# A change to a kernel

A Trainium2 kernel in Tile. Each change is traced through the code before it is run; then its result is given, and at the end why.

## The inputs

From the reference program:

~~~python
D_MODEL = 1024
BATCH = 1
SEQ = 512
DEPTH = 1
DEC_BATCH = 8
DEC_SEQ = 1
PAST_LEN = 4096
PAGE_SIZE = 128
RET_DK = 256
RET_HEADS = D_MODEL // 256
RET_DV = 2 * RET_DK
RET_QK = RET_HEADS * RET_DK
RET_V = RET_HEADS * RET_DV
RET_CHUNK = 128
ROPE_BASE = 10000.0
GM_GROUPS = 4
GM_WIDTH = D_MODEL
GM_CG = GM_WIDTH // GM_GROUPS
GM_CHUNK = 128
D_FF = ((8 * D_MODEL // 3 + 255) // 256) * 256
EPS = 1e-6
D_IN = 2 * RET_QK + 2 * RET_V + 2 * GM_WIDTH + 2 * D_MODEL
SPLIT_IDX = (
    RET_QK,
    2 * RET_QK,
    2 * RET_QK + RET_V,
    2 * RET_QK + 2 * RET_V,
    2 * RET_QK + 2 * RET_V + GM_WIDTH,
    2 * RET_QK + 2 * RET_V + 2 * GM_WIDTH,
    2 * RET_QK + 2 * RET_V + 2 * GM_WIDTH + D_MODEL,
)
kernel_name = "retention_gmlp_hybrid_step"
_drawn_inputs = setup_inputs
def setup_inputs(seed: int = 0) -> dict:
    key = jax.random.key(seed)
    ks = jax.random.split(key, 20)
    nrm = lambda k, shape, s: jax.random.normal(k, shape, jnp.float32) * s
    return {
        "x_prompt": nrm(ks[0], (BATCH, SEQ, D_MODEL), 1.0),
        "x_sample": nrm(ks[1], (DEC_BATCH, DEC_SEQ, D_MODEL), 1.0),
        "state_ret": nrm(ks[2], (DEPTH, DEC_BATCH, RET_HEADS, RET_DK, RET_DV), 0.5),
        "norm_mix_g": 1.0 + nrm(ks[3], (DEPTH, D_MODEL), 0.05),
        "w_in": nrm(ks[4], (DEPTH, D_MODEL, D_IN), D_MODEL ** -0.5),
        "w_ret_o": nrm(ks[5], (DEPTH, RET_V, D_MODEL), RET_V ** -0.5),
        "gm_ln_g": 1.0 + nrm(ks[6], (DEPTH, GM_WIDTH), 0.05),
        "gm_ln_b": nrm(ks[7], (DEPTH, GM_WIDTH), 0.02),
        "gm_ws": nrm(ks[8], (DEPTH, GM_GROUPS, GM_CHUNK, GM_CHUNK), GM_CHUNK ** -0.5),
        "gm_bs": 1.0 + nrm(ks[9], (DEPTH, GM_GROUPS, GM_CHUNK), 0.1),
        "w_gm_o": nrm(ks[10], (DEPTH, GM_WIDTH, D_MODEL), GM_WIDTH ** -0.5),
        "w_o": nrm(ks[11], (DEPTH, D_MODEL, D_MODEL), D_MODEL ** -0.5),
        "norm_ffn_g": 1.0 + nrm(ks[12], (DEPTH, D_MODEL), 0.05),
        "w_ffn_in": nrm(ks[13], (DEPTH, D_MODEL, 2 * D_FF), D_MODEL ** -0.5),
        "w_ffn_down": nrm(ks[14], (DEPTH, D_FF, D_MODEL), D_FF ** -0.5),
        "norm_final_g": 1.0 + nrm(ks[15], (D_MODEL,), 0.05),
    }
def setup_inputs(seed=0):
    import zlib
    import numpy as np
    out = dict(_drawn_inputs(seed))
    spreads = {}
    factors = {'gm_ln_b': 2.874}
    for name, (base, spread) in spreads.items():
        noise = np.random.default_rng([zlib.crc32(name.encode()), seed]).standard_normal(out[name].shape)
        drawn = base * np.exp(spread * noise) if base else spread * noise
        out[name] = __import__('jax').numpy.asarray(drawn.astype(out[name].dtype))
    for name, factor in factors.items():
        out[name] = (out[name] * factor).astype(out[name].dtype)
    return out
~~~

## The kernel

This version passes the check below.

~~~python
from contextlib import ExitStack, nullcontext
import concourse.bass as bass
import concourse.tile as tile
from concourse import mybir
from concourse._compat import with_exitstack
F32 = mybir.dt.float32
F32R = mybir.dt.float32r
I32 = mybir.dt.int32
AF = mybir.ActivationFunctionType
ALU = mybir.AluOpType
P = 128
D = 1024
KT = D // P
NP = 512
NS = 8
T = NP + NS
HT = T // 2
H = 4
DK = 256
DV = 512
NC = 4
G = 4
NF = 2816 // P
PAST = 4096
EPS = 1e-6
NBIG = 24
NACT = 10
NTMP = 5
NWARM = 16
def halves(ap):
    return ap.rearrange("p (a b) -> p a b", a=2)
@with_exitstack
def step_kernel(ctx: ExitStack, tc: tile.TileContext, io):
    nc = tc.nc
    const = ctx.enter_context(tc.tile_pool(name="const", bufs=1))
    wp = ctx.enter_context(tc.tile_pool(name="wp", bufs=2))
    wpools = {"wraw": [wp] * 3, "whi": [wp] * 2, "wlo": [wp] * 2}
    wturn = dict.fromkeys(wpools, 0)
    big = ctx.enter_context(tc.tile_pool(name="big", bufs=NBIG))
    tmp = ctx.enter_context(tc.tile_pool(name="tmp", bufs=NTMP))
    small = ctx.enter_context(tc.tile_pool(name="small", bufs=3))
    dram = ctx.enter_context(tc.tile_pool(name="dram", bufs=1, space=bass.MemoryType.DRAM))
    psm = ctx.enter_context(tc.tile_pool(name="psm", bufs=2, space=bass.MemoryType.PSUM))
    psa = ctx.enter_context(tc.tile_pool(name="psa", bufs=4, space=bass.MemoryType.PSUM))
    def ttile(name):
        return tmp.tile([P, T], F32, name=name, tag="tmp")
    def pair(name):
        return big.tile([P, 2, T], F32R, name=name, tag="big")
    def wide(name, dt=F32):
        return big.tile([P, 2, T], dt, name=name, tag="big")
    def flat(t):
        return t.rearrange("p a b -> p (a b)")[:, 0:D]
    def acc_psum(name):
        return psm.tile([P, 2, 512], F32, name=name, tag="mm")
    def aux(name):
        return psa.tile([P, 512], F32, name=name, tag="aux")
    def ev(ps):
        return ps[:, :, 0:HT]
    def wtile(kind, dt=F32R):
        pools = wpools[kind]
        pool = pools[wturn[kind] % len(pools)]
        wturn[kind] += 1
        return pool.tile([P, 8 * P], dt, name=kind, tag=kind, bufs=pools.count(pool))
    def split(hi, lo, src, hi_eng=None, lo_eng=None):
        if hi_eng is None:
            nc.scalar.copy(out=hi, in_=src)
        else:
            hi_eng.tensor_copy(out=hi, in_=src)
        (lo_eng or nc.vector).tensor_tensor(out=lo, in0=src, in1=hi.bitcast(F32), op=ALU.subtract)
    def weights(src, n, cuts=()):
        raw, hi, lo = wtile("wraw", F32), wtile("whi"), wtile("wlo")
        at = [0, *cuts, n]
        for a, b in zip(at, at[1:]):
            sl = slice(a * P, b * P)
            nc.sync.dma_start(out=raw[:, sl], in_=src[:, sl])
            split(hi[:, sl], lo[:, sl], raw[:, sl])
        return hi, lo
    def product(ps, w, at, x, first, last, fs=(0, 1)):
        sl = slice(at * P, (at + 1) * P)
        wh, wl = w[0][:, sl], w[1][:, sl]
        for n, (a, k) in enumerate(((wh, 0), (wh, 1), (wl, 0))):
            for f in fs:
                nc.tensor.matmul(
                    (ps[f] if isinstance(ps, list) else ps[:, f])[:, 0:HT], a, x[:, k, f * HT : (f + 1) * HT],
                    start=first and n == 0, stop=last and n == 2,
                )
    def small_rsqrt(v, n, parts=P):
        i0 = small.tile([P, 16], I32, name="rs_i0")[:parts, 0:n]
        y = small.tile([P, 16], I32, name="rs_y")[:parts, 0:n]
        t = small.tile([P, 16], F32, name="rs_t")[:parts, 0:n]
        nc.vector.tensor_scalar(out=i0, in0=v.bitcast(I32), scalar1=1, scalar2=None, op0=ALU.logical_shift_right)
        nc.vector.tensor_scalar(out=y, in0=i0, scalar1=-1.0, scalar2=float(0x5F3759DF), op0=ALU.mult, op1=ALU.add)
        y = y.bitcast(F32)
        for _ in range(3):
            nc.vector.scalar_tensor_tensor(out=t, in0=y, scalar=-0.5, in1=y, op0=ALU.mult, op1=ALU.mult)
            nc.vector.tensor_tensor(out=t, in0=t, in1=v, op=ALU.mult)
            nc.vector.scalar_tensor_tensor(out=y, in0=t, scalar=1.5, in1=y, op0=ALU.add, op1=ALU.mult)
        return y
    def stile(name, dt=F32):
        return tmp.tile([P, T], dt, name=name, tag="stat", bufs=4)
    def rsqrt_table(after):
        one = small.tile([P, 1], F32, name="one", bufs=1)
        nc.scalar.activation(out=one, in_=after[:, 0:1], func=AF.Abs_reciprocal_sqrt)
    def newton_rstd(out, ps, scale, n):
        y, v, t = (stile(f"rr_{x}")[:, 0:n] for x in "yvt")
        nc.vector.tensor_scalar(out=v, in0=ps, scalar1=scale, scalar2=EPS, op0=ALU.mult, op1=ALU.add)
        nc.scalar.activation(out=y, in_=v, func=AF.Abs_reciprocal_sqrt)
        nc.vector.scalar_tensor_tensor(out=t, in0=y, scalar=-0.5, in1=y, op0=ALU.mult, op1=ALU.mult)
        nc.vector.tensor_tensor(out=t, in0=t, in1=v, op=ALU.mult)
        nc.vector.scalar_tensor_tensor(out=out, in0=t, scalar=1.5, in1=y, op0=ALU.add, op1=ALU.mult)
    def row_rstd(out, ps, width):
        y, v, t = (stile(f"rr_{x}") for x in "yvt")
        for f in range(2):
            nc.vector.tensor_scalar(
                out=v[:, f * HT : (f + 1) * HT], in0=ps[f][:, 0:HT], scalar1=1.0 / width, scalar2=EPS,
                op0=ALU.mult, op1=ALU.add,
            )
        root = nc.scalar.activation(out=y, in_=v, func=AF.Abs_reciprocal_sqrt)
        nc.vector.scalar_tensor_tensor(out=t, in0=y, scalar=-0.5, in1=y, op0=ALU.mult, op1=ALU.mult)
        nc.vector.tensor_tensor(out=t, in0=t, in1=v, op=ALU.mult)
        nc.vector.scalar_tensor_tensor(out=out, in0=t, scalar=1.5, in1=y, op0=ALU.add, op1=ALU.mult)
        return root
    def add_square(acc, src, first, add=None):
        q = acc if first else stile("sqr")
        nc.scalar.activation(out=q, in_=src, func=AF.Square)
        if not first:
            (add or nc.gpsimd).tensor_tensor(out=acc, in0=acc, in1=q, op=ALU.add)
    def row_sums(acc):
        pr = [stile(f"sq{x}", F32R) for x in "hl"]
        split(pr[0], pr[1], acc)
        out = []
        for f in range(2):
            ps = aux("ps_ss")
            for k in range(2):
                nc.tensor.matmul(
                    ps[:, 0:HT], ones_r, pr[k][:, f * HT : (f + 1) * HT], start=k == 0, stop=k == 1
                )
            out.append(ps)
        return out
    def scaled_split(pr, src, g):
        nc.scalar.activation(out=pr[:, 0, :], in_=src, func=AF.Copy, scale=g)
        nc.vector.scalar_tensor_tensor(
            out=pr[:, 1, :], in0=src, scalar=g, in1=pr[:, 0, :].bitcast(F32), op0=ALU.mult, op1=ALU.subtract
        )
    ones_r = const.tile([P, P], F32R, name="ones_r")
    nc.vector.memset(ones_r.bitcast(F32), 1.0)
    ones_f = const.tile([P, P], F32, name="ones_f")
    nc.vector.memset(ones_f, 1.0)
    gains = const.tile([P, 3, KT], F32, name="gains")
    nc.gpsimd.dma_start(out=gains, in_=io["gains"])
    def load(name, shape, src):
        t = pa.tile(shape, F32, name=name)
        nc.sync.dma_start(out=t, in_=src)
        return t
    rstd = const.tile([P, T], F32, name="rstd")
    sq = const.tile([P, T], F32, name="sq")
    ident = const.tile([P, P], F32, name="ident")
    first = ExitStack()
    pa = first.enter_context(tc.tile_pool(name="pa", bufs=1))
    dec = first.enter_context(tc.tile_pool(name="dec", bufs=1))
    xg = []
    xs = []
    def x_load(kt):
        xs.append(ttile("xt") if kt < 4 else pa.tile([P, T], F32, name="xt", tag="rope", bufs=4))
        nc.sync.dma_start(out=xs[kt], in_=io["xT"][kt * P : (kt + 1) * P, :])
    def x_split(kt):
        xg.append(pair(f"xg{kt}"))
        scaled_split(xg[kt], xs[kt], gains[:, 0, kt : kt + 1])
    def z_tile(m, name, w=None):
        w = w or weights(io["w_in"][m], KT)
        ps = acc_psum(name)
        for kt in range(KT):
            product(ps, w, kt, xg[kt], kt == 0, kt == KT - 1)
        return ps
    warm = ttile("warm")[:, 0:HT].bitcast(F32R)
    nc.vector.memset(warm.bitcast(F32), 1.0)
    ps = aux("ps_warm")
    for _ in range(NWARM):
        nc.tensor.matmul(ps[:, 0:HT], ones_r, warm, start=True, stop=True)
    rsqrt_table(ones_f)
    x_load(0)
    w_first = [weights(io["w_in"][0], KT, (2, 4))]
    x_split(0)
    x_load(1)
    x_load(2)
    x_split(1)
    x_split(2)
    w_first.append(weights(io["w_in"][1], KT, (4,)))
    for kt in range(3, KT):
        x_load(kt)
        x_split(kt)
    for kt in range(KT):
        add_square(sq, xs[kt], kt == 0)
    cos_r = load("cos_r", [P, T], io["cos"])
    sin_r = load("sin_r", [P, T], io["sin"])
    nc.sync.dma_start(out=ident, in_=io["ident"])
    kdec = load("kdec", [P, NC * H], io["kdec"])
    def first_stats():
        row_rstd(rstd, row_sums(sq), D)
        nc.vector.tensor_tensor(out=cos_r, in0=cos_r, in1=rstd, op=ALU.mult)
        nc.vector.tensor_tensor(out=sin_r, in0=sin_r, in1=rstd, op=ALU.mult)
    scratch = [dram.tile([NS, 4, P], F32, name=f"qks{h}") for h in range(H)]
    br = []
    def unscaled(base, name):
        raw = wide(f"{name}raw")
        for i in range(2):
            ps = z_tile(base + i, f"{name}{i}", w_first and w_first.pop(0))
            nc.scalar.copy(out=halves(raw[:, i, :]), in_=ev(ps))
        return raw
    def rotated(base, name, raw=None):
        def turns(i, src):
            c, s = (pa.tile([P, T], F32, name=f"r{x}", tag="rope", bufs=4) for x in "cs")
            nc.vector.tensor_tensor(out=halves(c), in0=src, in1=halves(cos_r), op=ALU.mult)
            nc.vector.tensor_tensor(out=halves(s), in0=src, in1=halves(sin_r), op=ALU.mult)
            return c, s
        if raw is not None:
            (a, c), (b, d) = (turns(i, halves(raw[:, i, :])) for i in range(2))
        else:
            (a, c), (b, d) = (turns(i, ev(z_tile(base + i, f"{name}{i}"))) for i in range(2))
        out = wide(f"{name}f")
        nc.gpsimd.tensor_tensor(out=out[:, 0, :], in0=a, in1=d, op=ALU.subtract)
        nc.gpsimd.tensor_tensor(out=out[:, 1, :], in0=c, in1=b, op=ALU.add)
        return out
    def gate_out(h, gated):
        for m2 in range(KT // 2):
            w = weights(io["w_ret_o"][h, m2], 8)
            for s in range(2):
                ps = acc_psum("ps_ro")
                for j in range(NC):
                    product(ps, w, 4 * s + j, gated[j], j == 0, j == NC - 1)
                if h == 0:
                    if s == 0:
                        br.append(wide(f"br{m2}"))
                    nc.scalar.copy(out=halves(br[m2][:, s, :]), in_=ev(ps))
                else:
                    dst = halves(br[m2][:, s, :])
                    nc.vector.tensor_tensor(out=dst, in0=ev(ps), in1=dst, op=ALU.add)
    def head(h, prev, dec):
        gamma = 1.0 - 2.0 ** (-5 - h)
        q_raw = k_raw = None
        if h == 0:
            q_raw = unscaled(0, "q")
            k_raw = unscaled(8, "k")
            first_stats()
        qf = rotated(2 * h, "q", q_raw)
        qh, ql = wide("qh", F32R), wide("ql", F32R)
        split(qh[:, :, 0:NP], ql[:, :, 0:NP], qf[:, :, 0:NP])
        qks = small.tile([P, 4, NS], F32, name="qks", bufs=2)
        nc.vector.tensor_copy(out=qks[:, 0:2, :], in_=qf[:, :, NP:T])
        if prev is not None:
            prev.stats()
        kf = rotated(8 + 2 * h, "k", k_raw)
        kh, kl = wide("kh", F32R), wide("kl", F32R)
        split(kh[:, :, 0:NP], kl[:, :, 0:NP], kf[:, :, 0:NP])
        nc.vector.tensor_scalar(
            out=qks[:, 2:4, :], in0=kf[:, :, NP:T], scalar1=DK**-0.5, scalar2=None, op0=ALU.mult
        )
        dtab = pa.tile([P, NP], F32, name="dtab")
        nc.sync.dma_start(out=dtab, in_=io["dec"][h])
        kth, ktl = wide("kth", F32R), wide("ktl", F32R)
        def keys_by_token():
            for c2 in range(2):
                ps = aux("ps_kt")
                for cc in range(2):
                    c = 2 * c2 + cc
                    for d in range(2):
                        nc.tensor.transpose(
                            out=ps[:, cc * DK + d * P : cc * DK + (d + 1) * P],
                            in_=kf[:, d, c * P : (c + 1) * P], identity=ident,
                        )
                for cc in range(2):
                    c = 2 * c2 + cc
                    src = ps[:, cc * DK : (cc + 1) * DK]
                    dst = slice(cc * DK, (cc + 1) * DK)
                    g = kdec[:, h * NC + c : h * NC + c + 1]
                    nc.scalar.activation(out=kth[:, c2, dst], in_=src, func=AF.Copy, scale=g)
                    nc.vector.scalar_tensor_tensor(
                        out=ktl[:, c2, dst], in0=src, scalar=g, in1=kth[:, c2, dst].bitcast(F32),
                        op0=ALU.mult, op1=ALU.subtract,
                    )
        sch = wide("sch", F32R), wide("sch2", F32R)
        scl = wide("scl", F32R), wide("scl2", F32R)
        def score(s, k):
            return (sch, scl)[k][s // 2][:, s % 2, 0 : NP - s * P]
        def scores(s):
            n = NP - s * P
            ps = aux("ps_sc")
            i = 0
            for d in range(2):
                for a, b in ((kh, qh), (kh, ql), (kl, qh)):
                    nc.tensor.matmul(
                        ps[:, 0:n], a[:, d, s * P : (s + 1) * P], b[:, d, s * P : NP], start=i == 0, stop=i == 5
                    )
                    i += 1
            st = ttile("sct")
            nc.vector.tensor_tensor(out=st[:, 0:n], in0=ps[:, 0:n], in1=dtab[:, 0:n], op=ALU.mult)
            split(score(s, 0), score(s, 1), st[:, 0:n])
        vt = [wide(f"vt{i}", F32R) for i in range(4)]
        vs = small.tile([P, NC, NS], F32, name="vs", bufs=2)
        def vtile(c, k):
            return vt[2 * (c // 2) + k][:, c % 2, 0:DV]
        def value(j):
            pv = z_tile(16 + 4 * h + j, "ps_v")
            vf = ttile("vf")
            nc.vector.tensor_tensor(out=halves(vf), in0=ev(pv), in1=halves(rstd), op=ALU.mult)
            nc.vector.tensor_copy(out=vs[:, j, :], in_=vf[:, NP:T])
            return vf
        def value_by_token(j, vf):
            ps = aux("ps_vt")
            for c in range(NC):
                nc.tensor.transpose(out=ps[:, c * P : (c + 1) * P], in_=vf[:, c * P : (c + 1) * P], identity=ident)
            for c2 in range(2):
                src = ps[:, c2 * 256 : (c2 + 1) * 256].rearrange("p (a b) -> p a b", a=2)
                hi = vt[2 * c2][:, :, j * P : (j + 1) * P]
                lo = vt[2 * c2 + 1][:, :, j * P : (j + 1) * P]
                split(hi, lo, src)
        if prev is not None:
            gated = prev.gated()
        v0 = value(0)
        v1 = value(1)
        if prev is not None:
            gate_out(h - 1, gated)
        keys_by_token()
        ps = aux("ps_qk")
        nc.tensor.matmul(ps[0 : 4 * NS, 0:P], qks.rearrange("p j b -> p (j b)"), ident, start=True, stop=True)
        row = small.tile([4 * NS, P], F32, name="row", bufs=2)
        nc.scalar.copy(out=row, in_=ps[0 : 4 * NS, 0:P])
        nc.gpsimd.dma_start(out=scratch[h].rearrange("b j c -> j b c"), in_=row)
        value_by_token(0, v0)
        scores(0)
        scores(1)
        v2 = value(2)
        value_by_token(1, v1)
        scores(2)
        scores(3)
        v3 = value(3)
        value_by_token(2, v2)
        gts = []
        def gate(j):
            pg = z_tile(32 + 4 * h + j, "ps_g")
            if j % 2 == 0:
                gts.append(wide("gt"))
            g = gts[-1][:, j % 2, :]
            nc.vector.tensor_tensor(out=halves(g), in0=ev(pg), in1=halves(rstd), op=ALU.mult)
            nc.scalar.activation(out=g, in_=g, func=AF.Silu)
            return g
        os_ = small.tile([P, NC, NS], F32, name="os_", bufs=2)
        qkb = []
        def sample(b):
            S = dec.tile([P, NC, DK], F32, name="S", bufs=3)
            nc.sync.dma_start(out=S, in_=io["st"][b, h].rearrange("p (j d) -> p j d", j=NC))
            if b % 2 == 0:
                qkb.append(dec.tile([P, 2, 2, DK], F32, name="qkb", bufs=2))
                nc.gpsimd.dma_start(
                    out=qkb[-1], in_=scratch[h][b : b + 2].rearrange("b (a e) c -> b a (e c)", a=2).partition_broadcast(P)
                )
            qb, kb = (qkb[-1][:, b % 2, i, :] for i in range(2))
            kv = dec.tile([P, NC, DK], F32, name="kv", bufs=2)
            for j in range(NC):
                nc.scalar.activation(out=kv[:, j, :], in_=kb, func=AF.Copy, scale=vs[:, j, b : b + 1])
            nc.vector.scalar_tensor_tensor(out=S, in0=S, scalar=gamma, in1=kv, op0=ALU.mult, op1=ALU.add)
            nc.gpsimd.dma_start(out=io["rss"][b, h].rearrange("p (j d) -> p j d", j=NC), in_=S)
            for j in range(NC):
                junk = dec.tile([P, DK], F32, name="junk", bufs=1)
                nc.vector.scalar_tensor_tensor(
                    out=junk, in0=S[:, j, :], scalar=1.0, in1=qb, op0=ALU.mult, op1=ALU.mult,
                    accum_out=os_[:, j, b : b + 1],
                )
        of = [wide("of0"), wide("of1")]
        def output(j):
            ps = aux("ps_o")
            i = 0
            for s in range(NC):
                for k, l in ((0, 0), (0, 1), (1, 0)):
                    nc.tensor.matmul(
                        ps[:, s * P : NP], vtile(s, l)[:, j * P : (j + 1) * P], score(s, k),
                        start=i == 0, stop=i == 11,
                    )
                    i += 1
            nc.scalar.copy(out=of[j // 2][:, j % 2, 0:NP], in_=ps)
        def last_state():
            sf = wide("sf")
            for d in range(2):
                ps = aux("ps_s")
                i = 0
                for c in range(NC):
                    ksl = slice((c % 2) * DK + d * P, (c % 2) * DK + (d + 1) * P)
                    for a, l in ((kth, 0), (kth, 1), (ktl, 0)):
                        nc.tensor.matmul(ps, a[:, c // 2, ksl], vtile(c, l), start=i == 0, stop=i == 11)
                        i += 1
                nc.scalar.copy(out=sf[:, d, 0:DV], in_=ps)
            nc.gpsimd.dma_start(out=io["rsp"][h].rearrange("(a p) v -> p a v", p=P), in_=sf[:, :, 0:DV])
        gt = [gate(0)]
        value_by_token(3, v3)
        for b in range(2):
            sample(b)
        output(0)
        output(1)
        gt.append(gate(1))
        for b in range(2, 4):
            sample(b)
        output(2)
        output(3)
        gt.append(gate(2))
        for b in range(4, 6):
            sample(b)
        gt.append(gate(3))
        rsqrt_table(gt[3])
        for b in range(6, 8):
            sample(b)
        last_state()
        for i in range(2):
            nc.vector.tensor_copy(out=of[i][:, :, NP:T], in_=os_[:, 2 * i : 2 * i + 2, :])
        class Gating:
            def stats(self, pool=True):
                s = stile("oss")
                nc.scalar.activation(out=s, in_=of[0][:, 0, :], func=AF.Square)
                for j in range(1, NC):
                    q = stile("osq")
                    nc.scalar.activation(out=q, in_=of[j // 2][:, j % 2, :], func=AF.Square)
                    nc.vector.tensor_tensor(out=s, in0=s, in1=q, op=ALU.add)
                self.ro = stile("ro")
                self.root = row_rstd(self.ro, row_sums(s), DV)
                self.times = None if pool else nc.vector
                if pool:
                    for j in range(NC):
                        self.product(nc.gpsimd, j)
            def product(self, eng, j):
                eng.tensor_tensor(out=gt[j], in0=gt[j], in1=of[j // 2][:, j % 2, :], op=ALU.mult)
            def gated(self):
                out = []
                for j in range(NC):
                    if self.times:
                        self.product(self.times, j)
                    nc.vector.tensor_tensor(out=gt[j], in0=gt[j], in1=self.ro, op=ALU.mult)
                    pr = pair(f"gated{j}")
                    split(pr[:, 0, :], pr[:, 1, :], gt[j])
                    out.append(pr)
                return out
        return Gating()
    gating = None
    for h in range(H):
        gating = head(h, gating, dec)
    first.close()
    wq = ctx.enter_context(tc.tile_pool(name="wq", bufs=2))
    for k in wpools:
        wpools[k] = wpools[k] + [wq] * 2
    def sig_gate(m, name, out):
        pa = z_tile(m, name)
        nc.vector.tensor_tensor(out=halves(out), in0=ev(pa), in1=halves(rstd), op=ALU.mult)
        nc.scalar.activation(out=out, in_=out, func=AF.Sigmoid)
    def gmlp(gp):
        gvt = [flat(wide(f"gvt{c}")) for c in range(NC)]
        gvs = gp.tile([NS, D], F32, name="gvs")
        for j in range(KT):
            pv = z_tile(56 + j, "ps_gv")
            if j == 0:
                gating.stats(pool=False)
            t = ttile("gvf")
            nc.vector.tensor_tensor(out=halves(t), in0=ev(pv), in1=halves(rstd), op=ALU.mult)
            with tc.issue_after(gating.root.ins) if j == 0 else nullcontext():
                nc.scalar.activation(out=t, in_=t, func=AF.Gelu_apprx_tanh)
            ps = aux("ps_gvt")
            for c in range(NC):
                nc.tensor.transpose(out=ps[:, c * P : (c + 1) * P], in_=t[:, c * P : (c + 1) * P], identity=ident)
            ps2 = aux("ps_gvs")
            nc.tensor.matmul(ps2[0:NS, 0:P], t[:, NP:T], ident, start=True, stop=True)
            for c in range(NC):
                eng = nc.scalar.copy if c % 2 else nc.vector.tensor_copy
                eng(out=gvt[c][:, j * P : (j + 1) * P], in_=ps[:, c * P : (c + 1) * P])
            nc.scalar.copy(out=gvs[:, j * P : (j + 1) * P], in_=ps2[0:NS, 0:P])
            if j == 2:
                gated = gating.gated()
            if j == 4:
                gate_out(H - 1, gated)
        def bload(name, shape, src):
            t = gp.tile(shape, F32, name=name)
            nc.sync.dma_start(out=t, in_=src.partition_broadcast(P))
            return t
        bst = ttile("bst")[:, 0 : G * P]
        nc.sync.dma_start(out=bst, in_=io["bs"].partition_broadcast(P))
        ws00 = bload("ws00", [P, 2 * G], io["ws00"])
        lngb = gp.tile([P, 2, KT], F32, name="lngb")
        nc.sync.dma_start(out=lngb, in_=io["lngb"])
        lnr = gp.tile([NS, 2, D], F32, name="lnr")
        nc.sync.dma_start(out=lnr, in_=io["lnr"].partition_broadcast(NS))
        wst = gp.tile([P, G, P], F32, name="wst")
        nc.sync.dma_start(out=wst, in_=io["wsT"])
        nc.gpsimd.affine_select(
            out=wst, in_=wst, compare_op=ALU.is_ge, fill=0.0, base=0, pattern=[[0, G], [1, P]], channel_multiplier=-1
        )
        wsh = gp.tile([P, G, P], F32R, name="wsh")
        wsl = gp.tile([P, G, P], F32R, name="wsl")
        split(wsh, wsl, wst, hi_eng=nc.gpsimd, lo_eng=nc.gpsimd)
        ps = aux("ps_rows")
        for n, w in enumerate((wsh, wsl)):
            nc.tensor.matmul(ps, ones_r, w.rearrange("p g t -> p (g t)"), start=n == 0, stop=n == 1)
        bias = gp.tile([P, KT, P], F32, name="bias")
        for j in range(KT):
            gs = slice(j // 2 * P, (j // 2 + 1) * P)
            nc.vector.scalar_tensor_tensor(
                out=bias[:, j, :], in0=ps[:, gs], scalar=lngb[:, 1, j : j + 1], in1=bst[:, gs],
                op0=ALU.mult, op1=ALU.add,
            )
        mv = gp.tile([P, NC + 1, 2], F32, name="mv")
        nc.vector.memset(mv, 1.0)
        ve = gp.tile([P, NC + 1], F32, name="ve")
        for c in range(NC + 1):
            v, parts = (gvs, NS) if c == NC else (gvt[c], P)
            st = small.tile([P, 2, 6], F32, name="bst6", bufs=2)
            for i in range(2):
                nc.vector.bn_stats(out=st[:parts, i, :], in_=v[:, i * 512 : (i + 1) * 512])
            nc.vector.bn_aggr(out=mv[:parts, c, :], in_=st[:parts].rearrange("p a b -> p (a b)"))
        nc.vector.tensor_scalar(out=ve, in0=mv[:, :, 1], scalar1=EPS, scalar2=None, op0=ALU.add)
        r = small_rsqrt(ve, NC + 1)
        def center(v, c, parts=P):
            nc.vector.tensor_scalar(
                out=v, in0=v, scalar1=mv[:parts, c, 0:1], scalar2=r[:parts, c : c + 1],
                op0=ALU.subtract, op1=ALU.mult,
            )
        def ret_gate(i):
            s = ttile("sa")
            sig_gate(64 + i, "ps_ar", s)
            dst = br[i // 2][:, i % 2, :]
            nc.gpsimd.tensor_tensor(out=dst, in0=dst, in1=s, op=ALU.mult)
        mixed = [wide(f"mix{i}") for i in range(KT // 2)]
        def mix(c, hi, lo):
            for j2 in range(2):
                ps = aux("ps_mix")
                for jj in range(4):
                    j = 4 * j2 + jj
                    fs = slice(j * P, (j + 1) * P)
                    for n, (a, b) in enumerate(((hi, wsh), (hi, wsl), (lo, wsh))):
                        nc.tensor.matmul(
                            ps[:, jj * P : (jj + 1) * P], a[:, fs], b[:, j // 2, :], start=n == 0, stop=n == 2
                        )
                for jj in range(4):
                    j = 4 * j2 + jj
                    nc.vector.scalar_tensor_tensor(
                        out=mixed[j // 2][:, j % 2, c * P : (c + 1) * P], in0=ps[:, jj * P : (jj + 1) * P],
                        scalar=lngb[:, 0, j : j + 1], in1=bias[:, j, :], op0=ALU.mult, op1=ALU.add,
                    )
        for c in range(NC):
            center(gvt[c], c)
            hi, lo = flat(wide("gvh", F32R)), flat(wide("gvl", F32R))
            split(hi, lo, gvt[c])
            for i in (2 * c, 2 * c + 1):
                ret_gate(i)
            for i in (2 * c, 2 * c + 1):
                if i % 2 == 0:
                    sg.append(wide(f"sg{i // 2}"))
                sig_gate(72 + i, "ps_ag", sg[i // 2][:, i % 2, :])
            mix(c, hi, lo)
        center(gvs, NC, NS)
        nc.gpsimd.tensor_tensor(out=gvs, in0=gvs, in1=lnr[:, 0, :], op=ALU.mult)
        nc.gpsimd.tensor_tensor(out=gvs, in0=gvs, in1=lnr[:, 1, :], op=ALU.add)
        nc.gpsimd.dma_start(out=io["gmv"], in_=gvs)
        ps = aux("ps_gst")
        for j in range(KT):
            nc.tensor.matmul(
                ps[:, j * NS : (j + 1) * NS], gvs[:, j * P : (j + 1) * P], ident[0:NS, 0:NS], start=True, stop=True
            )
        for j in range(KT):
            g = j // 2
            nc.vector.tensor_scalar(
                out=mixed[g][:, j % 2, NP:T], in0=ps[:, j * NS : (j + 1) * NS], scalar1=ws00[:, g : g + 1],
                scalar2=ws00[:, G + g : G + g + 1], op0=ALU.mult, op1=ALU.add,
            )
        gm = []
        for j in range(KT):
            pu = z_tile(48 + j, "ps_gu")
            u = ttile("gu")
            nc.vector.tensor_tensor(out=halves(u), in0=ev(pu), in1=halves(rstd), op=ALU.mult)
            nc.scalar.activation(out=u, in_=u, func=AF.Gelu_apprx_tanh)
            nc.gpsimd.tensor_tensor(out=u, in0=u, in1=mixed[j // 2][:, j % 2, :], op=ALU.mult)
            pr = pair(f"gm{j}")
            split(pr[:, 0, :], pr[:, 1, :], u)
            gm.append(pr)
        return gm
    sg = []
    with tc.tile_pool(name="gp", bufs=1) as gp:
        gm = gmlp(gp)
    rsqrt_table(sg[-1][:, 1, :])
    mm = []
    for i in range(KT):
        w = weights(io["w_gm_o"][i], KT)
        ps = acc_psum("ps_gm")
        for kt in range(KT):
            product(ps, w, kt, gm[kt], kt == 0, kt == KT - 1)
        s = ttile("ms")
        nc.vector.tensor_tensor(out=halves(s), in0=ev(ps), in1=halves(sg[i // 2][:, i % 2, :]), op=ALU.mult)
        nc.gpsimd.tensor_tensor(out=s, in0=s, in1=br[i // 2][:, i % 2, :], op=ALU.add)
        pr = pair(f"m{i}")
        split(pr[:, 0, :], pr[:, 1, :], s)
        mm.append(pr)
    ORDER = "a s1 b s2 s3 s4 d".split()
    MEETS = dict(a=0, s1=1, b=2, d=6, s4=3, s3=5, s2=4)
    fp = ctx.enter_context(tc.tile_pool(name="fp", bufs=1))
    def sum_weights(src):
        def block(t):
            return t.rearrange("p (a b) -> p a b", a=2)
        def both(t):
            hi, lo = wtile("whi"), wtile("wlo")
            split(hi, lo, t)
            hi, lo = block(hi), block(lo)
            return [(hi[:, i], lo[:, i]) for i in range(2)]
        s13 = block(wp.tile([P, 8 * P], F32, name="s13", tag="wraw", bufs=3))
        for i in range(2):
            nc.sync.dma_start(out=s13[:, i], in_=src[:, 0])
        nc.gpsimd.dma_start(out=s13, in_=src[:, 1:3], accum_op=ALU.add)
        ab = block(wq.tile([P, 8 * P], F32, name="ab", tag="wraw", bufs=2))
        nc.sync.dma_start(out=ab, in_=src[:, 2:4])
        d = fp.tile([P, 4 * P], F32, name="d", bufs=1)
        nc.sync.dma_start(out=d, in_=src[:, 1])
        w = dict(zip("a b".split(), both(ab.rearrange("p a b -> p (a b)"))))
        w |= dict(zip("s1 s3".split(), both(s13.rearrange("p a b -> p (a b)"))))
        s24 = block(fp.tile([P, 8 * P], F32, name="s24", bufs=1))
        nc.vector.tensor_tensor(out=s24[:, 0], in0=s13[:, 0], in1=ab[:, 0], op=ALU.add)
        nc.vector.tensor_tensor(out=s24[:, 1], in0=s24[:, 0], in1=ab[:, 1], op=ALU.add)
        w |= dict(zip("s2 s4".split(), both(s24.rearrange("p a b -> p (a b)"))))
        w["d"] = tuple(wq.tile([P, 4 * P], F32R, name=f"wd{x}") for x in "hl")
        split(*w["d"], d)
        return w
    def sum_acts(fill, name, pairs):
        def slots(t):
            return t.rearrange("p a (b c) -> p (a b) c", b=2)
        out = [[] for _ in range(7)]
        tt, stt = nc.vector.tensor_tensor, nc.vector.scalar_tensor_tensor
        for j in range(pairs):
            x, y = (slots(wide("xsum")) for _ in range(2))
            h, l = slots(pair(f"{name}h{j}")), slots(pair(f"{name}l{j}"))
            if j % 2 == 0:
                more = [slots(pair(f"{name}m{j}{i}")) for i in range(3)]
            at = [(h, l, i, i) for i in range(4)]
            for i in range(3):
                n = 3 * (j % 2) + i, 6 + 3 * (j % 2) + i
                at.append((more[n[0] // 4], more[n[1] // 4], n[0] % 4, n[1] % 4))
            for parts, (th, tl, nh, nl) in zip(out, at):
                parts.append((th[:, nh], tl[:, nl]))
            def part(i):
                th, tl, nh, nl = at[i]
                split(th[:, nh], tl[:, nl], x[:, i] if i < 4 else y[:, i - 3])
            fine = j == pairs - 1
            fill(j, 0, x[:, 0], y[:, 0])
            tt(out=x[:, 1], in0=x[:, 0], in1=y[:, 0], op=ALU.subtract)
            if fine:
                part(0)
                part(1)
            fill(j, 1, x[:, 2], x[:, 3])
            if fine:
                part(2)
            stt(out=y[:, 1], in0=x[:, 3], scalar=-1.0, in1=x[:, 1], op0=ALU.mult, op1=ALU.subtract)
            if fine:
                part(4)
            tt(out=y[:, 2], in0=x[:, 3], in1=y[:, 0], op=ALU.subtract)
            if fine:
                part(5)
                part(3)
            stt(out=y[:, 3], in0=y[:, 1], scalar=-1.0, in1=x[:, 2], op0=ALU.mult, op1=ALU.subtract)
            if not fine:
                split(h, l, x)
                part(4)
                part(5)
            part(6)
        return out
    def seven(w, x, name, seen):
        ps = acc_psum(name)
        bank = [ps[:, 0, 0:HT], ps[:, 1, 0:HT], aux(f"{name}3")[:, 0:HT]]
        into = dict(a=0, b=2, s1=1, s2=0, s3=0, s4=1, d=0)
        begun = {2}
        for s in ORDER:
            to = into[s]
            acts = x[MEETS[s]]
            for k, (xh, xl) in enumerate(acts):
                sl = slice(k * P, (k + 1) * P)
                for n, (ww, xx) in enumerate(((w[s][0], xh), (w[s][0], xl), (w[s][1], xh))):
                    nc.tensor.matmul(
                        bank[to], ww[:, sl], xx, start=to not in begun,
                        stop=k == len(acts) - 1 and n == 2, skip_group_check=True,
                    )
                    begun.add(to)
            if s == "a":
                nc.scalar.copy(out=bank[2], in_=bank[0])
            seen(s, bank)
    hs = fp.tile([P, KT, T], F32, name="hs")
    sq = const.tile([P, T], F32, name="sq")
    for _ in range(4):
        nc.tensor.matmul(aux("ps_mark")[:, 0:HT], ones_r, mm[0][:, 0, 0:HT], start=True, stop=True)
    for i in range(KT):
        xt = ttile("xr")
        nc.sync.dma_start(out=xt, in_=io["xT"][i * P : (i + 1) * P, :])
        w = weights(io["w_o"][i], KT)
        ps = acc_psum("ps_wo")
        for kt in range(KT):
            product(ps, w, kt, mm[kt], kt == 0, kt == KT - 1)
        hi = hs[:, i, :]
        nc.vector.tensor_tensor(out=halves(hi), in0=ev(ps), in1=halves(xt), op=ALU.add)
        if i < KT - 1:
            add_square(sq, hi, i == 0)
    def fill_h(j, i, *parts):
        for f, x in enumerate(parts):
            nc.scalar.activation(
                out=x, in_=hs[:, 2 * j + i, f * HT : (f + 1) * HT], func=AF.Copy,
                scale=gains[:, 1, 2 * j + i : 2 * j + i + 1],
            )
    hx = sum_acts(fill_h, "hx", KT // 2)
    add_square(sq, hs[:, KT - 1, :], False, add=nc.vector)
    rstd = const.tile([P, T], F32, name="rstd")
    act = []
    L, R = slice(0, HT), slice(HT, T)
    def ffn_in(i):
        a, b = ttile("fa"), ttile("fb")
        def seen(s, bank):
            if s == "a":
                if i == 0:
                    row_rstd(rstd, row_sums(sq), D)
            elif s == "b":
                nc.vector.tensor_tensor(out=a[:, L], in0=bank[2], in1=rstd[:, L], op=ALU.mult)
            elif s == "s1":
                nc.scalar.activation(out=b[:, R], in_=bank[1], func=AF.Copy, scale=-1.0)
            elif s == "s2":
                nc.scalar.copy(out=a[:, R], in_=bank[0])
            elif s == "s3":
                nc.vector.tensor_tensor(out=b[:, R], in0=b[:, R], in1=bank[0], op=ALU.subtract)
            elif s == "s4":
                nc.vector.tensor_tensor(out=a[:, R], in0=a[:, R], in1=bank[1], op=ALU.add)
                nc.gpsimd.tensor_tensor(out=a[:, R], in0=a[:, R], in1=rstd[:, R], op=ALU.mult)
                nc.scalar.activation(out=a, in_=a, func=AF.Silu)
            else:
                nc.scalar.activation(out=b[:, L], in_=bank[0], func=AF.Copy, scale=-1.0)
                nc.gpsimd.tensor_tensor(out=b, in0=a, in1=b, op=ALU.mult)
        seven(sum_weights(io["w_ffn_in"][i].rearrange("p (s c) -> p s c", s=4)), hx, "ps_f", seen)
        pr = pair(f"act{i}")
        split(pr[:, 0, :], pr[:, 1, :], b)
        act.append(pr)
    def down(ps, w, k0, n, fs=(0, 1)):
        for k in range(n):
            product(ps, w, k, act[k0 + k], k == 0, k == n - 1, fs)
    def down_weights(i, k0, n):
        return weights(io["w_ffn_down"][i][:, k0 * P : (k0 + n) * P], n)
    def ffn_down(k0, n, last=False):
        for i in range(KT - last):
            ps = acc_psum("ps_fd")
            down(ps, down_weights(i, k0, n), k0, n)
            hi = hs[:, i, :]
            t = ttile("fd")
            nc.vector.tensor_tensor(out=halves(t), in0=ev(ps), in1=halves(rstd), op=ALU.mult)
            nc.vector.tensor_tensor(out=hi, in0=hi, in1=t, op=ALU.add)
            if last:
                add_square(sq, hi, i == 0, add=nc.vector)
                nc.scalar.activation(out=hi, in_=hi, func=AF.Copy, scale=gains[:, 2, i : i + 1])
    done = k0 = 0
    for n in (8, 8, 6):
        for i in range(done, min(k0 + NACT, NF)):
            ffn_in(i)
        done = min(k0 + NACT, NF)
        if k0 + n == NF:
            sq = const.tile([P, T], F32, name="sq")
            rsqrt_table(act[-1][:, 1, :].bitcast(F32))
        ffn_down(k0, n, k0 + n == NF)
        k0 += n
    k0 -= n
    i = KT - 1
    hi = hs[:, i, :]
    ps = [aux(f"ps_fd{f}") for f in range(2)]
    w = down_weights(i, k0, n)
    def last_half(f):
        cols = slice(f * HT, (f + 1) * HT)
        st = aux("ps_ss")
        t = ttile("fd")[:, 0:HT]
        nc.vector.tensor_tensor(out=t, in0=ps[f][:, 0:HT], in1=rstd[:, cols], op=ALU.mult)
        done = nc.vector.tensor_tensor(out=hi[:, cols], in0=t, in1=hi[:, cols], op=ALU.add)
        q = ttile("sq")[:, 0:HT]
        nc.scalar.activation(out=q, in_=hi[:, cols], func=AF.Square)
        nc.tensor.matmul(st[:, 0:HT], ones_f, sq[:, cols], start=True, stop=False)
        nc.tensor.matmul(st[:, 0:HT], ones_f, q, start=False, stop=True)
        nc.scalar.activation(out=hi[:, cols], in_=hi[:, cols], func=AF.Copy, scale=gains[:, 2, i : i + 1])
        return st, done
    def scaled_out(f, r, parts):
        cols = slice(f * HT, (f + 1) * HT)
        for k, m in parts:
            y = hs[:, k : k + m, cols]
            nc.vector.tensor_tensor(out=y, in0=y, in1=r.unsqueeze(1).broadcast_to([P, m, HT]), op=ALU.mult)
            nc.sync.dma_start(
                out=io["yT"].rearrange("(k p) t -> p k t", p=P)[:, k : k + m, cols], in_=y
            )
    rs = [ttile(f"r3{f}")[:, 0:HT] for f in range(2)]
    for f in range(2):
        down(ps, w, k0, n, (f,))
    st, _ = last_half(0)
    newton_rstd(rs[0], st[:, 0:HT], 1.0 / D, HT)
    st, done = last_half(1)
    with tc.issue_after(done.ins):
        scaled_out(0, rs[0], ((0, 2), (2, 2), (4, 2), (6, 2)))
    newton_rstd(rs[1], st[:, 0:HT], 1.0 / D, HT)
    scaled_out(1, rs[1], ((0, 4), (4, 3), (7, 1)))
def kernel(**inputs):
    import numpy as np
    import concourse.bacc as bacc
    from concourse.bass_utils import run_bass_kernel_spmd
    f = np.float32
    a = {k: np.asarray(v) for k, v in inputs.items()}
    def blocks(w, kt):
        k, m = w.shape
        return np.ascontiguousarray(w.reshape(kt, P, m // P, P).transpose(2, 1, 0, 3)).reshape(m // P, P, kt * P)
    arrays = {
        "xT": np.ascontiguousarray(np.concatenate([a["x_prompt"][0], a["x_sample"][:, 0]], 0).T),
        "st": np.ascontiguousarray(a["state_ret"][0].reshape(NS, H, DK, NC, P).transpose(0, 1, 4, 3, 2)).reshape(
            NS, H, P, NC * DK
        ),
        "w_in": blocks(a["w_in"][0], KT),
        "w_ret_o": np.ascontiguousarray(
            a["w_ret_o"][0].reshape(H, NC, P, 4, 2, P).transpose(0, 3, 2, 4, 1, 5)
        ).reshape(H, 4, P, 8 * P),
        "w_gm_o": blocks(a["w_gm_o"][0], KT),
        "w_o": blocks(a["w_o"][0], KT),
        "w_ffn_in": np.ascontiguousarray(
            a["w_ffn_in"][0].reshape(KT // 2, 2, P, 2, NF, P)[:, :, :, ::-1].transpose(4, 2, 3, 1, 0, 5)
        ).reshape(NF, P, 2 * KT * P),
        "w_ffn_down": blocks(a["w_ffn_down"][0], NF),
        "gains": np.ascontiguousarray(
            np.stack([a["norm_mix_g"][0], a["norm_ffn_g"][0], a["norm_final_g"]]).reshape(3, KT, P).transpose(2, 0, 1)
        ),
        "lngb": np.ascontiguousarray(
            np.stack([a["gm_ln_g"][0], a["gm_ln_b"][0]]).reshape(2, KT, P).transpose(2, 0, 1)
        ),
        "lnr": np.ascontiguousarray(np.stack([a["gm_ln_g"][0], a["gm_ln_b"][0]])),
        "wsT": np.ascontiguousarray(a["gm_ws"][0].transpose(2, 0, 1)),
        "bs": np.ascontiguousarray(a["gm_bs"][0]).reshape(-1),
        "ws00": np.concatenate([a["gm_ws"][0, :, 0, 0], a["gm_bs"][0, :, 0]]),
    }
    inv = (10000.0 ** (-(np.arange(DK // 2) / (DK // 2)))).astype(f)
    pos = np.concatenate([np.arange(NP), np.full(NS, PAST)]).astype(f)
    ang = (pos[None, :] * inv[:, None]).astype(np.float64)
    arrays["cos"] = np.cos(ang).astype(f)
    arrays["sin"] = np.sin(ang).astype(f)
    gam = 1.0 - 2.0 ** (-5.0 - np.arange(H))
    diff = np.arange(NP)[None, :] - np.arange(P)[:, None]
    arrays["dec"] = np.where(diff >= 0, gam[:, None, None] ** np.maximum(diff, 0)[None], 0.0).astype(f) * f(DK**-0.5)
    age = NP - 1 - (np.arange(NC)[None, None, :] * P + np.arange(P)[:, None, None])
    arrays["kdec"] = ((gam[None, :, None] ** age) * DK**-0.5).astype(f).reshape(P, H * NC)
    arrays["ident"] = np.eye(P, dtype=f)
    outs = {"yT": (D, T), "rsp": (H, DK, DV), "rss": (NS, H, P, NC * DK), "gmv": (NS, D)}
    nc = bacc.Bacc("TRN2", target_bir_lowering=False, num_devices=1)
    io = {k: nc.dram_tensor(f"in_{k}", v.shape, F32, kind="ExternalInput").ap() for k, v in arrays.items()}
    io |= {k: nc.dram_tensor(f"out_{k}", s, F32, kind="ExternalOutput").ap() for k, s in outs.items()}
    with tile.TileContext(nc, schedule_with_timeline_sim=True) as tc:
        step_kernel(tc, io)
    res = run_bass_kernel_spmd(nc, [{f"in_{k}": v for k, v in arrays.items()}], core_ids=[0]).results[0]
    y = res["out_yT"]
    return (
        np.ascontiguousarray(y[:, 0:NP].T)[None],
        np.ascontiguousarray(y[:, NP:T].T)[:, None],
        res["out_rsp"][None, None],
        np.ascontiguousarray(res["out_rss"].reshape(NS, H, P, NC, DK).transpose(0, 1, 4, 3, 2)).reshape(
            1, NS, H, DK, DV
        ),
        res["out_gmv"][None, :, None],
    )
~~~

## The check

Each version is built for the chip and then run in the instruction-level simulator with its race detector on. The run must end, and the outputs must be finite and agree with the reference within bounds. A version can fail by a data race, a semaphore race, a deadlock, NaN or inf, wrong values, a read of memory that it has not written, or a refusal by the build. The simulator fills memory that was never written with NaN and refuses most reads of bytes that still belong to an earlier tile. Tile gives a tile its slot at its first write; tiles of one tag take their slots in the order in which the code first writes them, while other ready work may be reordered; a deadlock over slots is found when the kernel is built. The race detector takes semaphore waits and drains, with what follows from them, as order. Queue order serves between TensorE's matmuls and transposes, except in the row-tile case below; on another engine it does not order a compute instruction's write after an earlier compute instruction's read, whatever the distance. It also counts as data races, when nothing orders them, two engines on one PSUM bank and 32-partition quadrant, reads included; two matmuls from different row tiles of one tiling mode into one bank and quadrant; and two Pool instructions in which different Q7 cores both read or both write the same 16 partitions, the cores being counted from each operand's start partition. A wait on an engine's compute instruction covers its earlier compute instructions. Most reads of SBUF or PSUM bytes last written under another tensor's name are refused, padding included.

## Change 1, to the kernel above

~~~diff
--- before.py
+++ after.py
@@ -101,10 +101,13 @@
     def rsqrt_table(after):
         one = small.tile([P, 1], F32, name="one", bufs=1)
         nc.scalar.activation(out=one, in_=after[:, 0:1], func=AF.Abs_reciprocal_sqrt)
-    def newton_rstd(out, ps, scale, n):
-        y, v, t = (stile(f"rr_{x}")[:, 0:n] for x in "yvt")
+    def newton_guess(ps, scale, n):
+        y, v = (stile(f"rr_{x}")[:, 0:n] for x in "yv")
         nc.vector.tensor_scalar(out=v, in0=ps, scalar1=scale, scalar2=EPS, op0=ALU.mult, op1=ALU.add)
         nc.scalar.activation(out=y, in_=v, func=AF.Abs_reciprocal_sqrt)
+        return v, y
+    def newton_step(out, v, y, n):
+        t = stile("rr_t")[:, 0:n]
         nc.vector.scalar_tensor_tensor(out=t, in0=y, scalar=-0.5, in1=y, op0=ALU.mult, op1=ALU.mult)
         nc.vector.tensor_tensor(out=t, in0=t, in1=v, op=ALU.mult)
         nc.vector.scalar_tensor_tensor(out=out, in0=t, scalar=1.5, in1=y, op0=ALU.add, op1=ALU.mult)
@@ -733,8 +736,8 @@
         pr = pair(f"act{i}")
         split(pr[:, 0, :], pr[:, 1, :], b)
         act.append(pr)
-    def down(ps, w, k0, n, fs=(0, 1)):
-        for k in range(n):
+    def down(ps, w, k0, n, fs=(0, 1), ks=None):
+        for k in ks or range(n):
             product(ps, w, k, act[k0 + k], k == 0, k == n - 1, fs)
     def down_weights(i, k0, n):
         return weights(io["w_ffn_down"][i][:, k0 * P : (k0 + n) * P], n)
@@ -764,36 +767,41 @@
     hi = hs[:, i, :]
     ps = [aux(f"ps_fd{f}") for f in range(2)]
     w = down_weights(i, k0, n)
-    def last_half(f):
-        cols = slice(f * HT, (f + 1) * HT)
-        st = aux("ps_ss")
+    def half(f):
+        return slice(f * HT, (f + 1) * HT)
+    def evict(f):
+        cols = half(f)
         t = ttile("fd")[:, 0:HT]
         nc.vector.tensor_tensor(out=t, in0=ps[f][:, 0:HT], in1=rstd[:, cols], op=ALU.mult)
         done = nc.vector.tensor_tensor(out=hi[:, cols], in0=t, in1=hi[:, cols], op=ALU.add)
         q = ttile("sq")[:, 0:HT]
         nc.scalar.activation(out=q, in_=hi[:, cols], func=AF.Square)
-        nc.tensor.matmul(st[:, 0:HT], ones_f, sq[:, cols], start=True, stop=False)
+        nc.scalar.activation(out=hi[:, cols], in_=hi[:, cols], func=AF.Copy, scale=gains[:, 2, i : i + 1])
+        return q, done
+    def square_sum(f, q):
+        st = aux("ps_ss")
+        nc.tensor.matmul(st[:, 0:HT], ones_f, sq[:, half(f)], start=True, stop=False)
         nc.tensor.matmul(st[:, 0:HT], ones_f, q, start=False, stop=True)
-        nc.scalar.activation(out=hi[:, cols], in_=hi[:, cols], func=AF.Copy, scale=gains[:, 2, i : i + 1])
-        return st, done
-    def scaled_out(f, r, parts):
-        cols = slice(f * HT, (f + 1) * HT)
+        return newton_guess(st[:, 0:HT], 1.0 / D, HT)
+    def scaled_out(f, v, y, parts):
+        r = ttile("r3")[:, 0:HT]
+        newton_step(r, v, y, HT)
         for k, m in parts:
-            y = hs[:, k : k + m, cols]
-            nc.vector.tensor_tensor(out=y, in0=y, in1=r.unsqueeze(1).broadcast_to([P, m, HT]), op=ALU.mult)
+            out = hs[:, k : k + m, half(f)]
+            nc.vector.tensor_tensor(out=out, in0=out, in1=r.unsqueeze(1).broadcast_to([P, m, HT]), op=ALU.mult)
             nc.sync.dma_start(
-                out=io["yT"].rearrange("(k p) t -> p k t", p=P)[:, k : k + m, cols], in_=y
+                out=io["yT"].rearrange("(k p) t -> p k t", p=P)[:, k : k + m, half(f)], in_=out
             )
-    rs = [ttile(f"r3{f}")[:, 0:HT] for f in range(2)]
-    for f in range(2):
-        down(ps, w, k0, n, (f,))
-    st, _ = last_half(0)
-    newton_rstd(rs[0], st[:, 0:HT], 1.0 / D, HT)
-    st, done = last_half(1)
+    down(ps, w, k0, n, (0,))
+    q, _ = evict(0)
+    down(ps, w, k0, n, (1,), range(n - 2))
+    first = square_sum(0, q)
+    down(ps, w, k0, n, (1,), range(n - 2, n))
+    q, done = evict(1)
+    second = square_sum(1, q)
     with tc.issue_after(done.ins):
-        scaled_out(0, rs[0], ((0, 2), (2, 2), (4, 2), (6, 2)))
-    newton_rstd(rs[1], st[:, 0:HT], 1.0 / D, HT)
-    scaled_out(1, rs[1], ((0, 4), (4, 3), (7, 1)))
+        scaled_out(0, *first, ((0, 2), (2, 2), (4, 2), (6, 2)))
+    scaled_out(1, *second, ((0, 4), (4, 3), (7, 1)))
 def kernel(**inputs):
     import numpy as np
     import concourse.bacc as bacc
~~~

### Trace

1. The diff, hunk by hunk.
- `newton_rstd` splits into `newton_guess` (tiles `rr_y`, `rr_v`) and `newton_step` (tile `rr_t`), all through `stile`, tag `stat`.
- `down` gains `ks=None`, so the k loop can be cut in two.
- `last_half` splits into `half`, `evict` (tag `tmp`: `fd`, `sq`) and `square_sum` (tag `aux`: `ps_ss`, then `newton_guess`).
- `scaled_out` now allocates `r3` (tag `tmp`) and calls `newton_step`; its views are renamed `out`.
- The driver order becomes: down 0, evict 0, down 1 for k 0..3, `square_sum(0)`, down 1 for k 4..5, evict 1, `square_sum(1)`, `scaled_out(0)`, `scaled_out(1)`.

2. The k loop. The final `n` is 6 and `k0` is 16 after `k0 -= n`. `range(n - 2)` gives k = 0..3 and `range(n - 2, n)` gives 4, 5. `ks or range(n)` takes the full range when `ks` is None, and both given ranges are non-empty. `product` gets `first` only at k = 0 and `last` only at k = 5, so the half-1 group has one start and one stop: 4 × 3 + 2 × 3 = 18 matmuls. The same count as before.

3. Does `square_sum(0)` in the middle of the half-1 group disturb the accumulation? `ps` is a list of two aux tiles, each a 2 KiB bank, and `ps_ss` is a third tile of that tag. The Trainium skill's PSUM page says a `first_mm` matmul clears the bits of its own bank only. The `start=True` of the `ps_ss` matmul is in another bank, so the open group keeps its bits.

4. PSUM slots. Tag `aux` has 4 slots. First writes run `ps_fd0`, `ps_fd1`, `ps_ss` (0), `ps_ss` (1): four tiles, and earlier holders of the tag have readers that come before them in the code. No fifth tile is asked for. This part fits.

5. Values in `evict`. `q` is the Square of `hi[:, cols]` before the in-place Copy with `gains[:, 2, ...]`; both run on ScalarE in the code's order and Tile tracks the dependency. `hi` still carries the unscaled value at the Square. `sq[:, half(f)]` holds the sum over tiles 0..6 from `add_square` in the last `ffn_down`. The sum of squares is the same as before.

6. Tag `tmp`, 5 slots. First writes are `fd`0, `sq`0, `fd`1, `sq`1, `r3`0, `r3`1. `fd`0 ends at the add into `hi`, and `sq`0 ends at the second matmul of `square_sum(0)`, neither of which needs a later tile of this tag. `r3`1, the sixth, can take the slot of `fd`0. Nothing blocks here.

7. Tag `stat`. The definition is `tmp.tile([P, T], dt, name=name, tag="stat", bufs=4)`: 4 slots, whatever the `[:, 0:n]` view. In the old order the first writes were v0, y0, t0, then v1, y1, t1. At t0 three tiles were live. v1 took the fourth slot, and y1 could wait for half 0's three-instruction Newton step, which needed no further tile, to free v0, y0 and t0.

8. The new order of first writes, by hand:
- `square_sum(0, q)`: `tensor_scalar(out=v...)` writes v0, slot A; the activation writes y0, slot B.
- `square_sum(1, q)`: v1 in slot C, y1 in slot D.
- `scaled_out(0, *first, ...)` calls `newton_step`, whose first instruction `scalar_tensor_tensor(out=t, in0=y, ...)` writes t0: a fifth tile.
- `scaled_out(1, *second, ...)` writes t1: a sixth.

9. Which of A to D can be free when t0 asks? v0 is read by `tensor_tensor(out=t, in0=t, in1=v)`, which comes after t0's first write and needs t0. y0 is read last by `scalar_tensor_tensor(out=out, in0=t, scalar=1.5, in1=y)`, which also needs t0. v1 and y1 are read by the second `newton_step`, whose first instruction writes t1. t1 comes after t0 in the tag's order and would need a slot itself, while its own instructions are what release v1 and y1. So A and B wait for t0, C and D wait for t1, t1 waits for t0, and t0 waits for one of A to D.

10. Could reordering avoid it, with t0 placed before v1? Tiles of one tag are first written in code order, so v1 and y1 come before t0 on every schedule. Neither depends on t0: v1 reads only the `ps_ss` of half 1, whose inputs are `q`, `sq` and `ones_f`. They get slots once the older `stat` tiles are released. Those older tiles are the `sqr` of `add_square` in `ffn_down`, each last read by the add into `acc`, and the `rr_*` of `row_rstd` at `ffn_in(0)`; all are finished before. Nothing outside the four holds a slot that could be released later to help t0.

11. Does `tc.issue_after(done.ins)` change this? It adds an edge from the evict-1 add to the VectorE work of `scaled_out(0)`. That makes t0 later, never earlier than v1, and frees no slot.

12. Remaining places. `first` rebinds the ExitStack name after `first.close()`, and no closure that still runs reads it. `r3` is written by `newton_step` before the broadcast multiply reads it. In `scaled_out`, parameter `y` is the Newton guess and `out` the slice of `hs`, so no name collides. The output slices 2+2+2+2 and 4+3+1 cover 8 tiles of each half. The VectorE operands are [P, 260] fp32, read from PSUM once per instruction, so they are legal.

13. Weighing. Arithmetic, banks and the `tmp` tag come through intact. The one fault is the `stat` tag: five tiles must be live together against 4 slots, on every schedule. The forecast is that the build finds a cycle over slots at the first instruction of the first `newton_step`, before any simulation takes place.

Verdict before the run: it deadlocks (chance of passing: 3 in 100).

### Result

The version deadlocked.

~~~text
DeadlockException: Deadlock detected!
Tile rr_t_13146 (needed by I-13147, InstTensorScalarPtr from kernel.py::111) is waiting for a slot of tag 'stat' of pool 'tmp' (bufs=4); all of that tag's slots are held by rr_v_13123, rr_v_13142, rr_y_13122, rr_y_13141.
If the tiles on a line above must be live at the same time, raise bufs= for their tag or give some of them another tag.
  line 855, in kernel: with tile.TileContext(nc, schedule_with_timeline_sim=True) as tc:
~~~

## Trying a fix

Step 9 found this fault. The message's `rr_t_13146`, needed by I-13147, is its t0; `rr_v_13123`, `rr_y_13122`, `rr_v_13142` and `rr_y_13141` hold all of `stat`, bufs=4. The repair must remove that fifth tile: `out`, otherwise unwritten until the step's last line, can hold `t`.

~~~diff
--- before.py
+++ after.py
@@ -108,5 +108,5 @@
         return v, y
     def newton_step(out, v, y, n):
-        t = stile("rr_t")[:, 0:n]
+        t = out
         nc.vector.scalar_tensor_tensor(out=t, in0=y, scalar=-0.5, in1=y, op0=ALU.mult, op1=ALU.mult)
         nc.vector.tensor_tensor(out=t, in0=t, in1=v, op=ALU.mult)
~~~

With `t = out` the tail asks `stat` for v0, y0, v1 and y1 only, which fit its 4 slots. Each Newton line then works elementwise in place on `r3`, with identical operand views, so the values stay. `r3` was already written there, so tag `tmp` gains no tile: the second `r3` can reuse the slot of `fd`. SBUF does not grow. The remaining risk is a fault that the early build stop hid, which looks small. Chance of passing: 94 in 100.

The patched version passed the check.

The run confirms that the tail fits `stat` once `t` shares `out`, with values in bounds; the patched version was not run on a chip. The patch cures the fault. It keeps the whole split; `r3` is merely first written two instructions earlier. "The repair must remove that fifth tile" is too strong: the message also allows more `bufs` or another tag. "Each Newton line then works elementwise in place" is false of the first, which reads `y`.

## Why change 1 failed

The rule comes from the code and from Tile's order of first writes: `stile` gives tag `stat` only `bufs=4`, and tiles of one tag are first written in code order, so a tile whose last read lies behind a later tile of its tag cannot free a slot for it.

Before the change, each half's Newton step, with its own temporary, stood in the code before the next half's guess. That order protected these lines.

On a chip. The build stops while the instructions are being ordered, so no program exists and nothing reaches a chip.

The trace in hindsight. Steps 7 to 10 decided it: four first writes before the first `rr_t`, each holder's last read behind an `rr_t` that has no slot yet.

Step 12 is false in "The VectorE operands are [P, 260] fp32": the output multiply works on `hs[:, k : k + m, half(f)]`, [P, m, 260] with m from 1 to 4, and reads SBUF.

Step 10 is incomplete in "Those older tiles are the `sqr` ... and the `rr_*`": the `sqh` and `sql` tiles of `row_sums(sq)` in `ffn_in(0)` also use the tag. They too are finished, so its conclusion holds.

The pass of the patched version bears out the readings of the split accumulation, the `aux` banks and the `tmp` tag under this check, as parts of one whole and not each alone.

To carry over. When a change moves first writes or last reads of a tag's tiles, as splitting a helper does, list the tag's first writes in the new code order. At each one, count the earlier tiles whose last read cannot run until this tile is written, and add the tile itself, temporaries included. The build deadlocks where that total exceeds `bufs`.
